# A change to a kernel

A Trainium2 kernel in Tile. Each change is traced through the code before it is run; then its result is given, and at the end why.

## The inputs

From the reference program:

~~~python
D_MODEL = 2048
BATCH = 1
SEQ = 256
DEPTH = 2
GRID_W = 64
CTX_LEN = 256
EPS = 1e-6
NA_HEADS = 8
NA_HEAD_DIM = 128
WIN_R = 8
WIN_C = 16
MLA_HEADS = 8
MLA_Q_RANK = 512
MLA_KV_RANK = 512
MLA_NOPE_DIM = 128
MLA_ROPE_DIM = 64
MLA_V_DIM = 128
MLA_SCALE = (MLA_NOPE_DIM + MLA_ROPE_DIM) ** -0.5
Q_BLOCK = 128
ROPE_BASE = 10000.0
DN_QK_HEADS = 16
DN_V_HEADS = 32
DN_K_DIM = 128
DN_V_DIM = 128
CONV_K = 5
CHUNK = 64
NA_WIDTH = NA_HEADS * NA_HEAD_DIM
MLA_WIDTH = MLA_HEADS * MLA_V_DIM
AB_MIX_WIDTH = NA_WIDTH + MLA_WIDTH
AB_SPLITS = (NA_WIDTH, NA_WIDTH, NA_WIDTH, MLA_Q_RANK, MLA_KV_RANK, MLA_ROPE_DIM, AB_MIX_WIDTH)
AB_IN_WIDTH = sum(AB_SPLITS)
DN_QK_WIDTH = DN_QK_HEADS * DN_K_DIM
DN_MIX_WIDTH = DN_V_HEADS * DN_V_DIM
DN_CONV_WIDTH = 2 * DN_QK_WIDTH + DN_MIX_WIDTH
DN_SPLITS = (DN_CONV_WIDTH, DN_MIX_WIDTH, 2 * DN_V_HEADS, 2 * DN_V_HEADS)
DN_IN_WIDTH = sum(DN_SPLITS)
F32 = jnp.float32
kernel_name = 'hybrid_na_mla_gdn_prefix_trunk'
def setup_inputs(seed: int = 0) -> dict:
    key = jax.random.key(seed)
    ks = iter(jax.random.split(key, 32))
    nrm = lambda shape, scale: jax.random.normal(next(ks), shape, F32) * scale
    ne, no = (DEPTH + 1) // 2, DEPTH // 2
    d = D_MODEL
    dt = jnp.exp(jax.random.uniform(next(ks), (no, 2, DN_V_HEADS), F32, minval=float(np.log(1e-3)), maxval=float(np.log(1e-1))))
    return {
        'x': nrm((BATCH, SEQ, d), 1.0),
        'c': nrm((BATCH, d), 1.0),
        'ctx': nrm((BATCH, CTX_LEN, d), 1.0),
        'c_ctx': nrm((d,), 1.0),
        'ab_w_mod': nrm((ne, d, 3 * d), d ** -0.5),
        'ab_b_mod': nrm((ne, 3 * d), 0.02),
        'ab_norm': 1.0 + nrm((ne, d), 0.1),
        'ab_w_in': nrm((ne, d, AB_IN_WIDTH), d ** -0.5),
        'ab_rpb': nrm((ne, NA_HEADS, 2 * WIN_R - 1, 2 * WIN_C - 1), 0.5),
        'ab_q_norm': 1.0 + nrm((ne, MLA_Q_RANK), 0.1),
        'ab_w_qb': nrm((ne, MLA_Q_RANK, MLA_HEADS * (MLA_NOPE_DIM + MLA_ROPE_DIM)), MLA_Q_RANK ** -0.5),
        'ab_kv_norm': 1.0 + nrm((ne, MLA_KV_RANK), 0.1),
        'ab_w_kvb': nrm((ne, MLA_KV_RANK, MLA_HEADS * (MLA_NOPE_DIM + MLA_V_DIM)), MLA_KV_RANK ** -0.5),
        'ab_w_out': nrm((ne, AB_MIX_WIDTH, d), AB_MIX_WIDTH ** -0.5),
        'dn_w_mod': nrm((no, d, 3 * d), d ** -0.5),
        'dn_b_mod': nrm((no, 3 * d), 0.02),
        'dn_norm': 1.0 + nrm((no, d), 0.1),
        'dn_w_in': nrm((no, d, DN_IN_WIDTH), d ** -0.5),
        'dn_conv': nrm((no, CONV_K, DN_CONV_WIDTH), CONV_K ** -0.5),
        'dn_a_log': jnp.log(jax.random.uniform(next(ks), (no, 2, DN_V_HEADS), F32, minval=1.0, maxval=16.0)),
        'dn_dt_bias': dt + jnp.log(-jnp.expm1(-dt)),
        'dn_o_norm': 1.0 + nrm((no, DN_V_DIM), 0.1),
        'dn_w_out': nrm((no, DN_MIX_WIDTH, d), DN_MIX_WIDTH ** -0.5),
        'final_norm': 1.0 + nrm((d,), 0.1),
    }
def setup_inputs(seed=0):
    import zlib
    import numpy as np
    out = dict(_drawn_inputs(seed))
    spreads = {}
    factors = {'ab_b_mod': 3.918,
     'ab_q_norm': 8.0,
     'ab_kv_norm': 4.017,
     'ab_rpb': 3.858,
     'dn_b_mod': 4.105}
    for name, (base, spread) in spreads.items():
        noise = np.random.default_rng([zlib.crc32(name.encode()), seed]).standard_normal(out[name].shape)
        drawn = base * np.exp(spread * noise) if base else spread * noise
        out[name] = __import__('jax').numpy.asarray(drawn.astype(out[name].dtype))
    for name, factor in factors.items():
        out[name] = (out[name] * factor).astype(out[name].dtype)
    return out
~~~

## The kernel

This version passes the check below. Parts that the changes do not touch are left out, as marked.

~~~python
import math
from contextlib import ExitStack, nullcontext
import concourse.bass as bass
import concourse.tile as tile
from concourse import mybir
from concourse._compat import with_exitstack
F32 = mybir.dt.float32
F32R = mybir.dt.float32r
AF = mybir.ActivationFunctionType
ALU = mybir.AluOpType
AX = mybir.AxisListType
PSUM = bass.MemoryType.PSUM
# ... lines 13 to 15 left out
T = 512
EPS = 1e-6
NA_SCALE = 128 ** -0.5
MLA_SCALE = 192 ** -0.5
NEG = -1.0e30
@with_exitstack
def trunk_kernel(ctx: ExitStack, tc: tile.TileContext, g):
    nc = tc.nc
    V, A, PE, P = nc.vector, nc.scalar, nc.tensor, nc.gpsimd
    const = ctx.enter_context(tc.tile_pool(name="const", bufs=1))
    wp = ctx.enter_context(tc.tile_pool(name="wp", bufs=2))
# ... lines 27 to 31 left out
    def scratch(name, shape):
        return dram.tile(shape, F32, name=name, tag=name)
    def cst(name, shape, src=None):
# ... lines 35 to 39 left out
    ident = cst("ident", [128, 128], g["ident"])
    ones = cst("ones", [128, 128])
# ... lines 42 to 55 left out
    def load_raw(src, n=1024):
# ... lines 57 to 59 left out
    def split(raw, m=1024):
        hi = wp.tile([128, 1024], F32R, name="whi", tag="whi", bufs=3)
        lo = wp.tile([128, 1024], F32R, name="wlo", tag="wlo", bufs=3)
# ... lines 63 to 65 left out
    def load_split(src, n=2048):
        return [split(load_raw(src[:, c:min(n, c + 1024)], min(1024, n - c)), min(1024, n - c))
                for c in range(0, n, 1024)]
    def dense(ps, w, off, kt, xh, xl, k0=0, sl=slice(0, T), first=True, last=True):
# ... lines 70 to 77 left out
    def dense2(ps, w, off, kt, x, k0=0, first=True, last=True):
# ... lines 79 to 98 left out
    def adaln(l, ps, pm, tp, order, bufs=3, after=None):
        wm, bmod, gain = ((g["ab_wm"], ab_bmod, ab_gain), (g["dn_wm"], dn_bmod, dn_gain))[l]
        for f0, n in order:
            ch, m = f0 // 4, 128 * n
            pmod = ps.tile([128, 512], F32, name="pmod", tag=pm[0], bufs=1)
            for kg in range(4):
                src = wm[ch, kg].rearrange("p (q c) -> p q c", q=4)[:, :, f0 % 4 * 128:f0 % 4 * 128 + m]
# ... lines 106 to 129 left out
            if 16 <= f0 < 32:
                f = slice(f0 - 16, f0 - 16 + n)
                V.tensor_scalar(Am[l][:, f, :], md, 1.0, None, op0=ALU.add)
                V.tensor_tensor(Am[l][:, f, :], Am[l][:, f, :], gain[:, f].unsqueeze(2).broadcast_to([128, n, 2]),
                                op=ALU.mult)
            yield
    def adaln_lanes(l, ps, pm, tp, chunks, after=None):
        wm, bmod, gain = ((g["ab_wm"], ab_bmod, ab_gain), (g["dn_wm"], dn_bmod, dn_gain))[l]
        for ch in chunks:
            acc = tp.tile([128, 2, 512], F32, name="lacc", tag="lacc", bufs=1)
            for kg in range(4):
                for i in range(2):
                    raw = tp.tile([128, 2, 512], F32, name="mraw", tag="mraw", bufs=3)
                    with tc.issue_after(after) if after else nullcontext():
                        nc.sync.dma_start(raw, wm[ch, kg].rearrange("p (q c) -> p q c", q=4)[:, 2 * i:2 * i + 2])
                    for q in range(2):
                        k = 4 * kg + 2 * i + q
                        for s in range(2):
                            if k == 0:
                                V.tensor_scalar(acc[:, s], raw[:, q], cond[:, k, s:s + 1], None, op0=ALU.mult)
                            else:
                                V.scalar_tensor_tensor(acc[:, s], raw[:, q], cond[:, k, s:s + 1], acc[:, s],
                                                       op0=ALU.mult, op1=ALU.add)
# ... lines 153 to 155 left out
            for j in range(4):
                for s in range(2):
                    PE.matmul(pt[:, j, s:s + 1], acc[:, s, j * 128:j * 128 + 128], ones[:, 0:1], start=True, stop=True)
            f = slice(4 * ch, 4 * ch + 4)
            md = mods[l][:, f]
            V.tensor_tensor(md, pt, bmod[:, f].unsqueeze(2).broadcast_to([128, 4, 2]), op=ALU.add)
            if 4 <= ch < 8:
                f = slice(4 * ch - 16, 4 * ch - 12)
                V.tensor_scalar(Am[l][:, f], md, 1.0, None, op0=ALU.add)
                V.tensor_tensor(Am[l][:, f], Am[l][:, f], gain[:, f].unsqueeze(2).broadcast_to([128, 4, 2]), op=ALU.mult)
# ... lines 166 to 170 left out
    def rstd_bcast(squares, nb, dim, ps, tag, tp, sq_tag="sq"):
        ss = ps.tile([128, 4], F32, name="ss", tag=tag, bufs=1)
        for tb in range(nb):
            for i, t in enumerate(squares[tb]):
                PE.matmul(ss[:, tb:tb + 1], t, ones[:, 0:1], start=i == 0, stop=i == len(squares[tb]) - 1)
        ms = tp.tile([128, 4], F32, name="ms", tag="ms")
        V.tensor_scalar(ms[:, :nb], ss[:, :nb], 1.0 / dim, EPS, op0=ALU.mult, op1=ALU.add)
        rs = tp.tile([128, 4], F32, name="rs", tag="rs")
        P.tensor_tensor(rs[:, :nb], ms[:, :nb], half[:, :nb], op=ALU.pow)
        dg = tp.tile([128, 4, 128], F32, name="dg", tag=sq_tag)
        rb = ps.tile([128, 512], F32, name="rb", tag=tag, bufs=1)
        for tb in range(nb):
            V.tensor_scalar(dg[:, tb], ident, rs[:, tb:tb + 1], None, op0=ALU.mult)
            PE.matmul(rb[:, tb * 128:(tb + 1) * 128], ones, dg[:, tb], start=True, stop=True)
# ... lines 185 to 187 left out
    def add_squares(acc, srcs, first, tp, n=T, sq_tag="sq", last=False):
# ... lines 189 to 195 left out
    def modulate(l, src, rb, hh, hl, tp, ks=range(KT)):
        for k in ks:
            h = tp.tile([128, T], F32, name="mh", tag="mh", bufs=3)
            for s in range(2):
                sl = slice(s * S, (s + 1) * S)
                shift = mods[l][:, k, s:s + 1]
                V.scalar_tensor_tensor(h[:, sl], src(k, s), Am[l][:, k, s:s + 1], rb[:, sl], op0=ALU.mult, op1=ALU.mult)
                A.activation(hh[:, k, sl], h[:, sl], AF.Identity, bias=shift)
                if k % 3 == 2:
                    V.scalar_tensor_tensor(hl[:, k, sl], h[:, sl], shift, hh[:, k, sl].bitcast(F32),
                                           op0=ALU.add, op1=ALU.subtract)
                else:
                    A.activation(h[:, sl], h[:, sl], AF.Identity, bias=shift)
            if k % 3 != 2:
                P.tensor_tensor(hl[:, k], h, hh[:, k].bitcast(F32), op=ALU.subtract)
# ... lines 211 to 214 left out
    x1d = scratch("x1d", [128, KT, S])
# ... lines 216 to 222 left out
    with tc.tile_pool(name="s0", bufs=2) as tp, tc.tile_pool(name="s0p", bufs=1, space=PSUM) as ps:
# ... lines 224 to 226 left out
        for j in range(0, KT, 4):
            for x, src in xs:
                nc.sync.dma_start(x[:, j:j + 4], src[:, j:j + 4])
        xq = tp.tile([128, 6, 4, S], F32, name="xq", tag="zs", bufs=1)
        sums = [xq[:, 0], xq[:, 1]]
        for j in range(0, KT, 4):
            for i, (x, _) in enumerate(xs):
                sq = xq[:, i if j == 0 else 2 + (j // 2 + i) % 4]
                A.activation(sq, x[:, j:j + 4], AF.Square)
                if j > 0:
                    V.tensor_tensor(sums[i], sums[i], sq, op=ALU.add)
        for t in sums:
            V.tensor_tensor(t[:, 0:2], t[:, 0:2], t[:, 2:4], op=ALU.add)
            V.tensor_tensor(t[:, 0], t[:, 0], t[:, 1], op=ALU.add)
        rb = rstd_bcast([b for t in sums for b in blocks_of(t[:, 0], n=S)], 4, D, ps, "pz3", tp)
# ... lines 242 to 255 left out
        for j, (k0, n) in enumerate(GROUPS):
            ahead = mods_of(j + 1) if j < end else iter(())
            for i in range(0, NS, 2):
# ... lines 259 to 262 left out
                for e in range(2):
                    if not own and j == 0:
                        A.copy(zs[:, i + e - NP], p[e])
# ... lines 266 to 275 left out
    with tc.tile_pool(name="ab", bufs=2, reuse_waits="tile") as tp, \
            tc.tile_pool(name="abp", bufs=2, space=PSUM, reuse_waits="tile") as ps:
        u, last_mm = NS, None
        mr = tc.alloc_tile_pool(name="mr", bufs=2)
        def later(pool, parts, after=None):
            for l, chunks, lanes in parts:
                if lanes:
                    yield from adaln_lanes(l, ps, "pm", pool, chunks, after)
                else:
                    yield from adaln(l, ps, ("pm", "pm"), pool, [(4 * ch, 4) for ch in chunks], after=after)
        ahead, pace = later(mr, ((0, range(8, 12), 1), (1, (0, 1), 1))), 1
        def unit(xh, xl, src=None):
            nonlocal u, last_mm
            if src is None:
                src = wab[u]
                u += 1
            p = mm_tile()
            for c in range(0, 2048, 1024):
                last_mm = dense(p, load_split(src[:, c:c + 1024], 1024), 0, 8, xh, xl, k0=c // 128, first=c == 0, last=c > 0)
# ... lines 295 to 300 left out
        def parts(src, name, n=T, scale=1.0, pool=None, bufs=1):
            t = (pool or tp).tile([128, 2, n], F32R, name=name, tag=name, bufs=bufs)
            both(t[:, 0], t[:, 1], src, scale)
            return t
        def both(hi, lo, src, scale=1.0):
            if scale == 1.0:
                A.copy(hi, src)
                V.tensor_tensor(lo, src, hi.bitcast(F32), op=ALU.subtract)
            else:
                A.mul(hi, src, scale)
                V.scalar_tensor_tensor(lo, src, scale, hi.bitcast(F32), op0=ALU.mult, op1=ALU.subtract)
        def product(ps, a, b, first, last):
            for i, (x, y) in enumerate(((0, 0), (0, 1), (1, 0))):
                PE.matmul(ps, a(x), b(y), start=first and i == 0, stop=last and i == 2)
        def attend(qT, kT, vT, h, bias=None, rope=None):
            pv = ps.tile([128, 4, 128], F32, name="pv", tag="tr", bufs=TR)
            for b in range(4):
                PE.transpose(pv[:, b], vT[:, b * 128:(b + 1) * 128], ident)
            vt = parts(pv.rearrange("p b d -> p (b d)"), "vt")
            po = ps.tile([128, T], F32, name="po", tag="st", bufs=1)
            for s in range(2):
                nk = 4 if s == 0 else 2
                c0 = 0 if s == 0 else S
                N = nk * 128
                PT = tp.tile([128, 2, 4, S], F32R, name="PT", tag="PT", bufs=1)
                for qb in range(2):
                    q0 = s * S + qb * 128
                    sp = ps.tile([128, T], F32, name="sp", tag="sp")
                    product(sp[:, :N], lambda i: qT[:, i, q0:q0 + 128], lambda i: kT[:, i, c0:T], True, rope is None)
                    if rope is not None:
                        qr, kr = rope
                        product(sp[:, :N], lambda i: qr[i][:, q0:q0 + 128], lambda i: kr[i][:, c0:T], False, True)
                    if s == 0 and bias is not None:
                        V.tensor_tensor(sp[:, :S], sp[:, :S], bias[:, qb], op=ALU.add)
                    mx = tp.tile([128, 1], F32, name="mx", tag="mx")
                    V.tensor_reduce(mx, sp[:, :N], axis=AX.X, op=ALU.max, negate=True)
                    pr = tp.tile([128, T], F32, name="pr", tag="pr")
                    sm = tp.tile([128, 1], F32, name="sm", tag="sm")
                    A.activation(pr[:, :N], sp[:, :N], AF.Exp, bias=mx, accum_out=sm)
                    rc = tp.tile([128, 1], F32, name="rc", tag="rc")
                    V.reciprocal(rc, sm)
                    V.tensor_scalar(pr[:, :N], pr[:, :N], rc, None, op0=ALU.mult)
                    pt = ps.tile([128, 4, 128], F32, name="pt", tag="tr", bufs=TR)
                    for b in range(nk):
                        PE.transpose(pt[:, b], pr[:, b * 128:(b + 1) * 128], ident)
                    qs = slice(qb * 128, (qb + 1) * 128)
                    both(PT[:, 0, :nk, qs], PT[:, 1, :nk, qs], pt[:, :nk])
                for b in range(nk):
                    c = (b if s == 0 else 2 + b) * 128
                    product(po[:, s * S:(s + 1) * S], lambda i: vt[:, i, c:c + 128], lambda i: PT[:, i, b],
                            b == 0, b == nk - 1)
                V.tensor_tensor(go[s][:, h], po[:, s * S:(s + 1) * S], go[s][:, h], op=ALU.mult)
        def keep(p, name):
            t = tp.tile([128, T], F32, name=name, tag=name, bufs=1)
            A.copy(t, p)
            return t
        def na_head(h):
            bias = tp.tile([128, 2, S], F32, name="bias", tag="bias")
            nc.sync.dma_start(bias, g["rpb"][h])
            qT = parts(unit(hh, hl), "qT", scale=NA_SCALE)
# ... lines 361 to 363 left out
        for h in range(7):
            attend(*na_head(h))
# ... lines 366 to 372 left out
        for i in range(2):
            qacc = rbl2[:, i]
            for j in range(4 * i, 4 * i + 4):
                A.copy(craw[:, j], unit(hh, hl))
                sq = add_squares(qacc, (craw[:, j],), j == 4 * i, tp, last=j == 4 * i + 3)
            rb = rstd_bcast(blocks_of(qacc, sq), 4, 512, ps, "pm", tp)
            V.tensor_copy(qacc, rb)
            rbl.append(qacc)
        krp = unit(hh, hl)
# ... lines 382 to 388 stand in the diff
            else:
                A.mul(out, p, scale)
            pp = ps.tile([128, S], F32, name="pp", tag="tr", bufs=TR)
            PE.matmul(pp, perm, out[:, :S], start=True, stop=True)
            t = tp.tile([128, S], F32, name="rtmp", tag="mtmp")
# ... lines 394 to 402 stand in the diff
        for i, gain in enumerate((q_gain, kv_gain)):
            for k in range(4):
                j = 4 * i + k
                V.scalar_tensor_tensor(craw[:, j], craw[:, j], gain[:, k:k + 1], rbl[i], op0=ALU.mult, op1=ALU.mult)
                A.copy(ch[:, j], craw[:, j])
                V.tensor_tensor(ch[:, 8 + j], craw[:, j], ch[:, j].bitcast(F32), op=ALU.subtract)
# ... lines 409 to 420 stand in the diff
            for j, (k0, name, sc) in enumerate(((0, "qT", MLA_SCALE), (4, "kT", 1.0), (4, "vT", 1.0))):
# ... lines 422 to 430 stand in the diff
        gx = parts_tile("gx")
        gh, gl = gx[:, 0], gx[:, 1]
        for k in range(KT):
            for s in range(2):
                sl = slice(s * S, (s + 1) * S)
                A.copy(gh[:, k, sl], go[s][:, k])
                V.tensor_tensor(gl[:, k, sl], go[s][:, k], gh[:, k, sl].bitcast(F32), op=ALU.subtract)
        x1 = [abx.tile([128, KT, S], F32, name="x1A", tag="xA"), abx.tile([128, KT, S], F32, name="x1B", tag="xB")]
        qacc = tp.tile([128, T], F32, name="qacc", tag="rope", bufs=1)
        for j in range(KT):
# ... lines 441 to 446 left out
            for s in range(2):
                sl = slice(s * S, (s + 1) * S)
                V.scalar_tensor_tensor(x1[s][:, j], p[:, sl], mods[0][:, 32 + j, s:s + 1], xr[:, sl],
                                       op0=ALU.mult, op1=ALU.add)
# ... lines 451 to 458 left out
        modulate(1, lambda k, s: x1[s][:, k], rb, hh, hl, tp)
        steps(ahead)
        mr.release()
    abx.release()
    dnp = ctx.enter_context(tc.tile_pool(name="dnp", bufs=1, reuse_waits="tile"))
    def dcst(name, shape, src=None):
        t = dnp.tile(shape, F32, name=name, tag=name)
# ... lines 466 to 473 stand in the diff
    egm = dcst("egm", [128, 2, 128])
    eglb = dcst("eglb", [128, 2, 2, 128])
    DW = g["dn_w"]
    U_BA, U_K, U_Q, U_Z, U_V = 0, 1, 17, 33, 65
    spk = [scratch(f"spk{i}", [128, 768]) for i in range(16)]
    spt = [scratch(f"spt{i}", [128, 1024]) for i in range(16)]
# ... lines 480 to 485 stand in the diff
        n = sl.stop - sl.start
        dense(p[:, :n], w, 0, KT, hh, hl, sl=sl)
        return p[:, :n]
    turn = {}
    def alt(name, shape):
        turn[name] = 1 - turn.get(name, 1)
        return vp.tile(shape, F32, name=name, tag=f"{name}{turn[name]}", bufs=1)
    def conv_begin(p, ch, out, x):
        x = x[:, :p.shape[-1]]
        A.copy(x, p)
        A.activation(out, p, AF.Copy, scale=taps[:, ch, 2:3])
        return x
    def conv_taps(x, ch, out, which):
        p3 = x.rearrange("p (s t) -> p s t", t=S)
        o3 = out.rearrange("p (s t) -> p s t", t=S)
        for t in which:
            d = t - 2
            i0, i1 = max(0, -d), S - max(0, d)
            V.scalar_tensor_tensor(o3[:, :, i0:i1], p3[:, :, i0 + d:i1 + d], taps[:, ch, t:t + 1], o3[:, :, i0:i1],
                                   op0=ALU.mult, op1=ALU.add)
    def pair(t):
        return slice(0, 4, 3) if t == 0 else slice(1, 3)
    def tile_act(dst, src, func, halves):
        for st in range(dst.shape[-1] // 128):
            d, c = dst[:, st * 128:(st + 1) * 128], src[:, st // 2 * S:st // 2 * S + S]
# ... lines 511 to 516 left out
    def by_pair(dst, src):
        A.copy(dst.rearrange("p s (h b i) -> p s b h i", h=2, b=2), src.rearrange("p s (b h i) -> p s b h i", b=2, h=2))
    def by_chunk(dst, src):
        for b in range(2):
            for h in range(2):
                nc.sync.dma_start(dst[64 * h + 32 * b:64 * h + 32 * b + 32], src[quad(b, h)])
    def quad(b, h):
        q = 2 * b + h
        return slice(32 * q, 32 * q + 32)
    FULL, XS = slice(0, T), slice(0, S)
    vp = ctx.enter_context(tc.tile_pool(name="vp", bufs=2, reuse_waits="tile"))
    def conv_silu(u, sl, ch, halves):
        return conv_of(dunit(u, sl), ch, halves)
    def conv_of(p, ch, halves):
        n = p.shape[-1]
        acc = vp.tile([128, T], F32, name="acc", tag="acc")[:, :n]
        conv_taps(conv_begin(p, ch, acc, alt("cin", [128, T])), ch, acc, (1, 3, 0, 4))
# ... lines 534 to 537 left out
    def project(u, p):
        for i in range(p.shape[-1] // 128):
            x = x_of[u].rearrange("p (c i) -> p c i", c=4)[:, pair(i % 2)]
            V.scalar_tensor_tensor(x, p[:, i * 128:i * 128 + 128].rearrange("p (h i) -> p h i", h=2),
                                   mods[1][:, 32 + u, 0:1], x, op0=ALU.mult, op1=ALU.add)
    with tc.tile_pool(name="dn", bufs=2, reuse_waits="tile") as tp, \
            tc.tile_pool(name="dnps", bufs=2, space=PSUM, reuse_waits="tile") as ps:
        gst = tp.tile([128, 2, 16, 4, 2], F32, name="gst", tag="QKm", bufs=1)
        km = tp.tile([128, 1024], F32, name="km", tag="kq0", bufs=1)
        bst = km[:, 0:256].rearrange("p (u a k s h) -> p u a k s h", u=8, a=2, k=2, s=4)
# ... lines 548 to 557 stand in the diff
        t2 = tp.tile([128, T], F32, name="t2", tag="rhs")
        nea = tp.tile([128, 1], F32, name="nea", tag="nea", bufs=1)
        hi = slice(64, 128)
        A.activation(bg[:64], p[:64], AF.Sigmoid)
        A.activation(t1[hi], p[hi], AF.Identity, bias=ad[hi, 1:2])
        A.activation(t2[hi], t1[hi], AF.Abs)
        A.activation(t2[hi], t2[hi], AF.Exp, scale=-1.0)
        A.activation(t2[hi], t2[hi], AF.Ln, bias=1.0)
        V.scalar_tensor_tensor(t1[hi], t1[hi], 0.0, t2[hi], op0=ALU.max, op1=ALU.add)
        A.activation(nea[hi], ad[hi, 0:1], AF.Exp)
        V.tensor_scalar(bg[hi], t1[hi], nea[hi], -1.0, op0=ALU.mult, op1=ALU.mult)
        pb = ps.tile([128, 4, 128], F32, name="pb", tag="ks")
        bgp = alt("ac2", [128, T])
        tile_act(bgp, bg, AF.Copy, True)
        for st in range(4):
            PE.transpose(pb[:, st], bgp[:, st * 128:(st + 1) * 128], ident)
        for d in range(2):
            V.tensor_copy(gst[:, d], pb[:, :, 64 + 32 * d:96 + 32 * d].rearrange("p s (k h) -> p k s h", h=2))
            bs = pb[:, :, 32 * d:32 * d + 32].rearrange("p s (u k h) -> p k u s h", k=2, h=2)
# ... lines 577 to 585 stand in the diff
                PE.matmul(pg[:, i], l, gfl[:, d], start=True, stop=True)
            for h in range(2):
                a = (d + h) % 2
                r = slice(64 * h, 64 * h + 64)
                A.activation(neg[r, a], pg[r, 0], AF.Exp)
                A.activation(egm[r, a], pg[r, 1], AF.Exp)
                A.activation(eglb[:, a, h], pg[:, 2 + h], AF.Exp)
        V.tensor_scalar(neg, neg, -1.0, None, op0=ALU.mult)
        NTs = {}
        def head(kh):
            sg, k2 = kh // 2, kh % 2
            nrm = tp.tile([128, 4], F32, name="nrm", tag="nrm")
# ... lines 598 to 603 stand in the diff
                PE.transpose(pt[:, st], ack[:, st * 128:(st + 1) * 128], ident)
            junk = tp.tile([128, 128], F32, name="junk", tag="qtok", bufs=1)
            for st in range(4):
                A.activation(junk, pt[:, st], AF.Square, accum_out=nrm[:, st:st + 1])
            acq = conv_of(pq, kh, False)
            sq = km[:, 512:768].rearrange("p (s t) -> p s t", s=2)
            A.activation(sq.rearrange("p s t -> p (s t)"), acq, AF.Square)
            yield
            ss = ps.tile([128, 2], F32, name="qss", tag="tr", bufs=1)
            for st in range(2):
                PE.matmul(ss[:, st:st + 1], sq[:, st], ones[:, 0:1], start=True, stop=True)
            V.tensor_scalar(qeps[:, kh], ss, 128 * EPS, 128 * EPS * EPS, op0=ALU.mult, op1=ALU.add)
            sp = tp.tile([128, 1792], F32, name="sp", tag="sp", bufs=1)
            kq = sp[:, 0:768].rearrange("p (s t) -> p s t", s=6)
            ktok = sp[:, 768:1280].rearrange("p (s t) -> p s t", s=4)
            AT = sp[:, 1280:1792].rearrange("p (a t h i) -> p a t h i", a=2, t=2, h=2)
            ak = ack.rearrange("p (s t) -> p s t", s=4)
            by_pair(kq[:, 0:2], ak[:, 0:2])
            by_pair(kq[:, 4:6], ak[:, 2:4])
            A.copy(kq[:, 2:4], acq.rearrange("p (s t) -> p s t", s=2))
            A.copy(ktok, pt)
            P.tensor_tensor(nrm, nrm, epsv, op=ALU.add)
# ... lines 626 to 641 stand in the diff
            kk = ps.tile([128, 4, 128], F32, name="kk", tag="kk", bufs=1)
            for st in range(4):
                kt = st if st < 2 else st + 2
                for b in range(2):
                    for h in range(2):
                        r, c, m = quad(b, h), slice(64 * h + 32 * b, 64 * h + 32 * b + 32), slice(64 * h, 64 * h + 64)
# ... lines 648 to 661 stand in the diff
            by_chunk(spt[kh], sp[:, 768:1792])
        def inverse(sg):
            NTu = NTs[sg].rearrange("p a k s h i -> p (a k s h) i")
            U = tp.tile([128, 2, 32, 64], F32, name="U", tag="U", bufs=1)
            X = tp.tile([128, 32, 32], F32, name="X", tag="X", bufs=1)
            L = tp.tile([128, 32, 32], F32, name="L", tag="L", bufs=1)
            P.memset(U[64:128, 0, 0:16, 0:32], 0.0)
            P.memset(U[0:64, 1, 16:32, 32:64], 0.0)
            for b in range(2):
                r = slice(64 * b, 64 * b + 64)
# ... lines 672 to 674 left out
            V.tensor_tensor(bt, bst[:, sg].rearrange("p a k s h -> p a (k s) h"),
                            kinv[:, 2 * sg:2 * sg + 2].rearrange("p k s -> p (k s)").unsqueeze(1).unsqueeze(3)
                            .broadcast_to([128, 2, 8, 2]), op=ALU.mult)
            bv = tp.tile([128, 32], F32, name="bv", tag="bv", bufs=1)
            V.transpose(bv, bt.rearrange("p a c h -> p (a c h)"))
            P.memset(X, 0.0)
            P.memset(X.rearrange("p i j -> p (i j)")[:, 0:1024:33], 1.0)
            for k in range(31):
                rows, cols = slice(k + 1, 32), slice(0, k + 1)
                n, m = 31 - k, k + 1
                o = tp.tile([128, 16 * 16], F32, name="outer", tag="outer")[:, :n * m].rearrange("p (n m) -> p n m", n=n)
                V.scalar_tensor_tensor(o, L[:, rows, k:k + 1].broadcast_to([128, n, m]), bv[:, k:k + 1],
                                       X[:, k:k + 1, cols].broadcast_to([128, n, m]), op0=ALU.mult, op1=ALU.mult)
                V.tensor_tensor(X[:, rows, cols], X[:, rows, cols], o, op=ALU.subtract)
                yield
            (V if sg == 7 else P).tensor_tensor(X, X, bv.unsqueeze(2).broadcast_to([128, 32, 32]), op=ALU.mult)
            for b in range(2):
                r, c = slice(64 * b, 64 * b + 64), slice(32 * b, 32 * b + 32)
                V.transpose(U[r, 0, :, c].rearrange("p u i -> p i u"), X[r])
                yield
                V.transpose(U[r, 1, :, c].rearrange("p u j -> p j u"), X[r].rearrange("p i j -> p j i"))
                yield
            lo, hi = slice(0, 32), slice(32, 64)
            def left(d):
                px = ps.tile([128, 16, 32], F32, name="px", tag="xu")
                for u in range(16):
                    for h in range(2):
                        r1, r2 = quad(0, h), quad(1, h)
                        PE.matmul(px[r2, u], NTu[r1, 16 * d + u, hi], U[r1, 1, 16 * d + u, lo], start=True, stop=True,
# ... lines 704 to 711 left out
            pu = [ps.tile([128, 16, 32], F32, name="pu", tag="xu") for _ in range(2)]
            for u in range(16):
                for d in range(2):
                    for h in range(2):
                        r2 = quad(1, h)
                        out = quad(0, h) if d == 0 else r2
                        ab = Xs[d][r2, u], U[r2, 0, 16 * d + u, hi]
                        PE.matmul(pu[d][out, u], ab[d], ab[1 - d], start=True, stop=True,
                                  tile_position=(r2.start, out.start))
            for d in range(2):
                out, off = (slice(0, 64), hi) if d == 0 else (slice(64, 128), lo)
                A.copy(U[out, d, 16 * d:16 * d + 16, off], pu[d][out])
# ... lines 724 to 761 left out
        def v_store(kh, j, pv):
            for st, t in enumerate(v_of[kh]):
                for i in range(2):
                    A.activation(t[:, i, j], pv[:, 2 * st + i], AF.Copy, scale=vnorm[:, kh, 2 * st + i:2 * st + i + 1])
        def values(kh):
            v_tiles(kh)
            for j in range(2):
                ac2 = conv_silu(U_V + 2 * kh + j, FULL, 32 + 2 * kh + j, False)
                pv = ps.tile([128, 4, 128], F32, name="pvv", tag="tr", bufs=1)
                for st in range(4):
                    PE.transpose(pv[:, st], ac2[:, st * 128:(st + 1) * 128], ident)
# ... lines 773 to 810 left out
        for n, tag, size in (("b", "NT0", 2048), ("c", "NT1", 2048), ("e", "U", 4096), ("f", "sp", 1792), ("g", "kq0", 1024),
# ... lines 812 to 815 left out
        for t in ubc + ubx + ab:
            P.memset(t, 0.0)
        zb = [ubx, ubc, ab]
        kq = [pair_of((("g", 0), ("g", 1)), [4, 128]),
              [tp.tile([128, 2, 128], F32, name="kq1", tag=t, bufs=1) for t in ("QKm", "qtok")]]
# ... lines 821 to 830 left out
        ksp = tp.tile([128, 2, 2, 2, 128], F32R, name="ksp", tag="X", bufs=1)
        vns = pair_of((("f", 6), ("h", 0)), [2, 128])
        def blocks(dst, src):
            nc.sync.dma_start(dst[0:64, :, :, 0:64], src[0:64])
            for a in range(2):
                nc.sync.dma_start(dst[64:128, a, :, 64:128], src[64:128, 1 - a])
# ... lines 837 to 851 left out
        def split_keys(o):
            h, l = ksp[:, o.s, 0], ksp[:, o.s, 1]
            A.copy(h, o.kt)
            P.tensor_tensor(l, o.kt, h.bitcast(F32), op=ALU.subtract)
        def step(o, n):
# ... lines 857 to 864 left out
            pks = ps.tile([128, 4, 128], F32, name="pks", tag=("xu", "kk")[s], bufs=2 - s)
            if not first:
                for i in range(2 - s):
                    for h in range(2):
                        r = slice(64 * h, 64 * h + 64)
                        PE.matmul(pks[r, 2 * i:2 * i + 2], o.kq[:, 2 * i + t, r], St[:, (h + a) % 2],
                                  start=True, stop=True, tile_position=(0, r.start))
                R = Rs[s]
                for e in range(2):
                    V.scalar_tensor_tensor(R[:, e], pks[:, e], neg[:, a, u0 + e:u0 + e + 1], o.v[:, t, e],
                                           op0=ALU.mult, op1=ALU.add)
            if s == 0 and n < 2:
                for e in range(2):
                    A.activation(o.ot[:, t, e], pks[:, 2 + e], AF.Copy, scale=neg[:, a, u0 + e:u0 + e + 1])
            yield
            ptr = ps.tile([128, 4, 128], F32, name="ptr", tag="ks")
            for e in range(2):
                PE.matmul(ptr[:, e], o.ub[:, a, t * 2 + e], R[:, e], start=True, stop=True)
            if not last:
                vs = vss[s]
                for e in range(2):
                    A.activation(vs[0][:, e], ptr[:, e], AF.Copy, scale=egm[:, a, u0 + e:u0 + e + 1])
            if s == 0:
                vn = vns[n % 2]
                A.copy(vn, ptr[:, 0:2])
            if not last:
                for e in range(2):
                    V.scalar_tensor_tensor(vs[1][:, e], ptr[:, e], egm[:, a, u0 + e:u0 + e + 1],
                                           vs[0][:, e].bitcast(F32), op0=ALU.mult, op1=ALU.subtract)
            yield
            if not last:
                p0 = pks[:, 2:4] if s == 1 else ps.tile([128, 2, 128], F32, name="psu", tag="xu")
                psu = [p0, ptr[:, 2:4]]
                for i, (x, y) in enumerate(((0, 0), (0, 1), (1, 0))):
                    for h in range(2):
                        r = slice(64 * h, 64 * h + 64)
                        PE.matmul(psu[h].rearrange("p h v -> p (h v)"), ksp[r, s, x, t],
                                  vs[y][r].rearrange("p h v -> p (h v)"), start=i == 0, stop=i == 2,
                                  tile_position=(64 * h, 0))
                for h in range(2):
                    d = (h + a) % 2
                    if first:
                        A.copy(St[:, d], psu[h])
                    else:
                        for e in range(2):
                            V.scalar_tensor_tensor(St[:, d, e], St[:, d, e], eglb[:, a, h, u0 + e:u0 + e + 1],
                                                   psu[h][:, e], op0=ALU.mult, op1=ALU.add)
# ... lines 912 to 954 left out
        def hi():
            j = len(wt)
            if j < len(W):
# ... lines 958 to 960 left out
                A.copy(h, raws[j])
                wt.append([h])
        def lo():
            j = len(wt) - 1
            if len(wt[j]) == 1:
                h = wt[j][0]
                w = wp.tile([128, 1024], F32R, name="wlo", tag="wlo", bufs=3)
                V.tensor_tensor(w, raws[j], h.bitcast(F32), op=ALU.subtract)
# ... lines 969 to 982 left out
        def value_unit(q):
            o = Unit()
            o.kh, o.j = 1 + q // 2, q % 2
            o.ch = 32 + 2 * o.kh + o.j
# ... lines 987 to 997 left out
        def gate(k, n, go=None):
# ... lines 999 to 1001 left out
            A.copy(gh[:, k:k + n], go)
            P.tensor_tensor(gl[:, k:k + n], go, gh[:, k:k + n].bitcast(F32), op=ALU.subtract)
# ... lines 1004 to 1026 left out
        order = tc.manual_schedule(engines={mybir.EngineType.PE, mybir.EngineType.DVE, mybir.EngineType.Activation})
        order.__enter__()
        hi(), lo()
# ... lines 1030 to 1034 left out
        for st in range(-2, 64 + LAG):
# ... lines 1036 to 1051 left out
            X = step(xs[j], m) if j >= 0 else nothing()
# ... lines 1053 to 1062 left out
            if prev is not None and st % 2 == 0:
                acc = vp.tile([128, T], F32, name="acc", tag="acc")
                x = conv_begin(prev.p, prev.ch, acc, vp.tile([128, T], F32, name="cin", tag="cin0", bufs=1))
# ... lines 1066 to 1070 left out
            take(X, 1)
            take(C, 1)
            hi()
            take(dn, cut[0])
            if prev is not None and st % 2 == 0:
                conv_taps(x, prev.ch, acc, (1, 3))
            if not vals:
                lo()
            if m < 2:
                take(fins, 1)
            take(X, 1)
            take(C, 1)
            if prev is not None and st % 2 == 1:
                pv = ps.tile([128, 4, 128], F32, name="pvv", tag="tr", bufs=1)
                for b in range(4):
                    PE.transpose(pv[:, b], ac2[:, b * 128:(b + 1) * 128], ident)
# ... lines 1087 to 1090 left out
            if not vals:
                hi()
            take(dn, cut[1])
            lo()
            take(X, 1)
            take(C, 1)
            take(dn, cut[2])
            take(X, 1)
            if x is not None and prev is not None and st % 2 == 0:
                conv_taps(x, prev.ch, acc, (0, 4))
# ... lines 1101 to 1121 left out
        for u in [v for e in range(KT - NE) for v in (e, NE + e)]:
            k0 = 24 if u < NE else 0
            w = load_split(g["dn_wo"][u][:, 128 * k0:], 4096 - 128 * k0)
            p = mm_tile() if i % 2 else ps.tile([128, T], F32, name="mm2", tag="ks")
# ... lines 1126 to 1135 left out
        for u in range(0, KT, 2):
            x = xp_of[u // 2]
            V.tensor_tensor(x, x, rb[:, :S].unsqueeze(1).broadcast_to([128, 2, S]), op=ALU.mult)
            (nc.sync, nc.scalar)[u // 2 % 2].dma_start(g["out"][:, u:u + 2], x)
def _layout(inputs):
    import numpy as np
    f = lambda n: np.ascontiguousarray(np.asarray(inputs[n]))
    r = {}
    def fm(a):
        return np.ascontiguousarray(a.T.reshape(-1, 128, a.shape[0]).transpose(1, 0, 2))
    def units(w, kt=None):
        K, C = w.shape
        return np.ascontiguousarray(w.reshape(K // 128, 128, C // 128, 128).transpose(2, 1, 0, 3)).reshape(C // 128, 128, K)
# ... lines 1149 to 1151 left out
    cond = np.empty((128, KT, 2), np.float32)
# ... lines 1153 to 1155 left out
    r["vecs"] = np.ascontiguousarray(np.concatenate(
        [vec(f("ab_norm")[0]), vec(f("dn_norm")[0]), vec(f("final_norm")), vec(f("ab_q_norm")[0]),
         vec(f("ab_kv_norm")[0]), vec(f("ab_b_mod")[0]), vec(f("dn_b_mod")[0]), vec(f("dn_o_norm")[0])], 1))
    for l, n in (("ab_wm", "ab_w_mod"), ("dn_wm", "dn_w_mod")):
        w = f(n)[0].reshape(4, 4, 128, 12, 512)
        r[l] = np.ascontiguousarray(w.transpose(3, 0, 2, 1, 4)).reshape(12, 4, 128, 2048)
    w = f("ab_w_in")[0]
    o = np.cumsum([0, 1024, 1024, 1024, 512, 512, 64, 2048])
    na = np.arange(3072).reshape(3, 8, 128).transpose(1, 0, 2).reshape(-1)
    kr = np.arange(o[5], o[6])
    cols = np.concatenate([np.arange(o[6], o[7]), na[:2688], np.arange(o[3], o[5]), kr, kr, na[2688:]])
    r["ab_w"] = units(w[:, cols])
    wq = f("ab_w_qb")[0].reshape(512, 8, 192)
    wkv = f("ab_w_kvb")[0].reshape(512, 8, 256)
    r["ab_wqr"] = np.ascontiguousarray(units(wq[:, :, 128:].reshape(512, 512)).transpose(1, 0, 2)).reshape(128, 2048)
    wb = np.concatenate([wq[:, :, :128], wkv], 2).reshape(512, 8 * 384)
    r["ab_wb"] = np.ascontiguousarray(units(wb).reshape(8, 3, 128, 512).transpose(0, 2, 1, 3)).reshape(8, 128, 1536)
    r["ab_wo"] = units(f("ab_w_out")[0])
    t = np.arange(256)
    row, col = t // 64, t % 64
    c0 = np.clip(col - 8, 0, 48)
# ... lines 1177 to 1180 left out
    rpp = np.concatenate([rp.reshape(8, -1), np.full((8, 1), NEG, np.float32)], 1)
    idx = np.where(inside, dr * 31 + np.clip(dc, 0, 30), 15 * 31)
    r["rpb"] = np.ascontiguousarray(rpp[:, idx].reshape(8, 2, 128, 256).transpose(0, 2, 1, 3))
    r["ident"] = np.eye(128, dtype=np.float32)
    p = np.arange(128)
    d = p % 64
    inv = (np.float32(10000.0) ** (-np.arange(16, dtype=np.float32) / np.float32(16))).astype(np.float32)
    pos = np.where((d < 32)[:, None], row[None, :], col[None, :]).astype(np.float32)
    ang = (pos * inv[d % 16][:, None]).astype(np.float32)
    sgn = np.where(d % 32 < 16, -1, 1).astype(np.float32)[:, None]
    perm = np.zeros((128, 128), np.float32)
    perm[p ^ 16, p] = 1
    r["ropet"] = np.concatenate([np.cos(ang).astype(np.float32), np.sin(ang).astype(np.float32) * sgn, perm], 1)
    w = f("dn_w_in")[0]
    cols = np.concatenate([np.arange(12288, 12416), np.arange(2048, 4096), np.arange(0, 2048),
                           np.arange(8192, 12288), np.arange(4096, 8192)])
    r["dn_w"] = units(w[:, cols])
    r["taps"] = np.ascontiguousarray(f("dn_conv")[0].reshape(5, 64, 128).transpose(2, 1, 0))
    ad = np.zeros((128, 2), np.float32)
    ad[64:, 0] = f("dn_a_log")[0].reshape(-1)
    ad[64:, 1] = f("dn_dt_bias")[0].reshape(-1)
    r["ad"] = ad
    r["dn_wo"] = units(f("dn_w_out")[0])
    p, j = np.arange(128)[:, None], np.arange(128)[None, :]
    h = lambda n: n % 64 // 32
    t = lambda n: n // 64 * 32 + n % 32
    hj, tj = j // 64, j % 64
    c = np.arange(64)[None, :]
# ... lines 1209 to 1217 stand in the diff
    import concourse.tile as _tile
    nc = _bacc.Bacc("TRN2", target_bir_lowering=False, num_devices=1)
    g = {n: nc.dram_tensor(n, a.shape, F32, kind="ExternalInput").ap() for n, a in arrays.items()}
    g["out"] = nc.dram_tensor("out", (128, KT, S), F32, kind="ExternalOutput").ap()
    with _tile.TileContext(nc, schedule_with_timeline_sim=True) as tc:
        trunk_kernel(tc, g)
    return nc
def kernel(**inputs):
    import numpy as np
# ... lines 1227 to 1230 left out
    o = np.asarray(r.results[0]["out"])
    return np.ascontiguousarray(o.transpose(2, 1, 0)).reshape(1, S, D)
~~~

## The check

Each version is built for the chip and then run in the instruction-level simulator with its race detector on. The run must end, and the outputs must be finite and agree with the reference within bounds. A version can fail by a data race, a semaphore race, a deadlock, NaN or inf, wrong values, a read of memory that it has not written, or a refusal by the build. The simulator fills memory that was never written with NaN and refuses most reads of bytes that still belong to an earlier tile. Tile gives a tile its slot at its first write; tiles of one tag take their slots in the order in which the code first writes them, while other ready work may be reordered; a deadlock over slots is found when the kernel is built.

## Change 1, to the kernel above

~~~diff
--- before.py
+++ after.py
@@ -382,7 +382,7 @@
         rt = tp.tile([128, 2 * S + 128], F32, name="ropet", tag="ropet", bufs=1)
         nc.scalar.dma_start(rt, g["ropet"])
         cosT, sinT, perm = rt[:, :S], rt[:, S:2 * S], rt[:, 2 * S:]
-        def roped(p, hi, lo, scale):
+        def roped(p, scale, parts_of):
             out = tp.tile([128, T], F32, name="rope", tag="rope", bufs=1)
             if scale == 1.0:
                 A.copy(out, p)
@@ -394,9 +394,10 @@
             V.tensor_tensor(t, pp, sinT, op=ALU.mult)
             V.tensor_tensor(out[:, :S], out[:, :S], cosT, op=ALU.mult)
             V.tensor_tensor(out[:, :S], out[:, :S], t, op=ALU.add)
-            both(hi, lo, out)
+            for r, hi, lo in parts_of:
+                both(hi, lo, out[r])
         kr = tp.tile([128, 2, T], F32R, name="kr", tag="kr", bufs=1)
-        roped(krp, kr[:, 0], kr[:, 1], 1.0)
+        roped(krp, 1.0, [(slice(0, 128), kr[:, 0], kr[:, 1])])
         na7 = na_head(7)
         cx = parts_tile("cx")
         ch, qr = cx[:, 0], cx[:, 1]
@@ -409,12 +410,16 @@
         cr.release()
         mr = tc.alloc_tile_pool(name="mr2", bufs=2, reuse_waits="tile")
         ahead = later(mr, ((1, (2, 3, 8), 0),))
+        rows = slice(0, 64), slice(64, 128)
         attend(*na7)
         w = load_split(g["ab_wqr"])
         for j in range(4):
             p = mm_tile()
             dense(p, w, j * 512, 4, ch, ch[:, 8:])
-            roped(p, qr[:, j], qr[:, 4 + j], MLA_SCALE)
+            for e in range(2):
+                A.activation(qr[rows[1 - e], 4 * j + 2 * e:4 * j + 2 * e + 2],
+                             ones[rows[1 - e], 0:1].unsqueeze(2).broadcast_to([64, 2, T]), AF.Copy, scale=0.0)
+            roped(p, MLA_SCALE, [(rows[e], *[qr[rows[e], 4 * j + 2 * e + i] for i in range(2)]) for e in range(2)])
         for h in range(8):
             w = load_split(g["ab_wb"][h], 1536)
             o = []
@@ -422,9 +427,8 @@
                 p = mm_tile()
                 last_mm = dense(p, w, j * 512, 4, ch, ch[:, 8:], k0)
                 o.append(keep(p, name) if name == "vT" else parts(p, name, scale=sc))
-            r = slice(64 * (h % 2), 64 * (h % 2) + 64)
             steps(ahead, 1)
-            attend(*o, 8 + h, None, ([qr[r, 4 * i + h // 2] for i in range(2)], [kr[r, i] for i in range(2)]))
+            attend(*o, 8 + h, None, ([qr[:, 2 * h + i] for i in range(2)], [kr[:, i] for i in range(2)]))
         steps(ahead)
         steps(later(mr, ((1, (9,), 0),), last_mm))
         pace = 0
@@ -466,8 +470,8 @@
         if src is not None:
             nc.sync.dma_start(t, src)
         return t
-    incl = dcst("incl", [128, 3, 64], g["dnc"][:, 1152:1344].rearrange("p (a n) -> p a n", a=3))
-    seg = dnp.tile([128, 3, 128], F32R, name="seg", tag="seg")
+    side = dnp.tile([128, 3, 64], F32R, name="side", tag="side")
+    idr = dnp.tile([128, 128], F32R, name="idr", tag="idr")
     taps = dcst("taps", [128, 64, 5], g["taps"])
     ad = dcst("ad", [128, 2], g["ad"])
     neg = dcst("neg", [128, 2, 128])
@@ -480,6 +484,7 @@
     spu = [scratch(f"spu{i}", [128, 2, 16, 64]) for i in range(8)]
     spz = [scratch(f"spz{i}", [128, 2, S]) for i in range(16)]
     god = scratch("god", [128, 28, S])
+    sums = [scratch(f"sums{d}", [128, 256]) for d in range(2)]
     def dunit(u, sl):
         w = load_split(DW[u])
         p = mm_tile()
@@ -548,10 +553,12 @@
         kinv, knorm = [km[:, c:c + 64].rearrange("p (k s) -> p k s", s=4) for c in (256, 320)]
         vnorm = tp.tile([128, 16, 4], F32, name="vnorm", tag="vnorm", bufs=1)
         qeps = tp.tile([128, 16, 2], F32, name="qeps", tag="qeps", bufs=1)
-        ch = tp.tile([128, 1792], F32, name="cumh", tag="sp", bufs=1)[:, :1152].rearrange("p (a n) -> p a n", a=9)
-        nc.sync.dma_start(ch, g["dnc"][:, 0:1152].rearrange("p (a n) -> p a n", a=9))
+        cons = tp.tile([128, 1792], F32, name="cons", tag="sp", bufs=1)[:, :1600]
+        nc.sync.dma_start(cons, g["dnc"])
+        ch = cons[:, 0:768].rearrange("p (a n) -> p a n", a=6)
         cum, rest, hones = ch[:, 0:2], ch[:, 2:4], ch[:, 4:6]
-        A.copy(seg, ch[:, 6:9])
+        A.copy(side, cons[:, 768:960].rearrange("p (a n) -> p a n", a=3))
+        A.copy(idr, ident)
         p = dunit(U_BA, FULL)
         bg = vp.tile([128, T], F32, name="bg", tag="acc")
         t1 = vp.tile([128, T], F32, name="t1", tag="acc")
@@ -577,9 +584,26 @@
             for k in range(2):
                 V.tensor_copy(bst[:, :, d, k], bs[:, k])
         gfl = gst.rearrange("p a k s h -> p a (k s h)")
-        ghl = [tp.tile([128, 2, 128], F32R, name=f"ghl{i}", tag=f"ghl{i}", bufs=1) for i in range(2)]
-        A.copy(ghl[0], gfl)
-        V.tensor_tensor(ghl[1], gfl, ghl[0].bitcast(F32), op=ALU.subtract)
+        pgt = ps.tile([128, 2, 128], F32, name="pgt", tag="ks")
+        for d in range(2):
+            PE.matmul(pgt[:, d], gfl[:, d], cum[:, d], start=True, stop=True)
+        gts = tp.tile([128, 2, 2, 128], F32R, name="gts", tag="X", bufs=1)
+        gcol = [tp.tile([128, 8, 64], F32R, name=f"gcol{d}", tag="rhs") for d in range(2)]
+        grow = [tp.tile([128, 2, 128], F32R, name=f"grow{d}", tag=f"ghl{d}", bufs=1) for d in range(2)]
+        for d in range(2):
+            A.copy(gts[:, d, 0], pgt[:, d])
+            V.tensor_tensor(gts[:, d, 1], pgt[:, d], gts[:, d, 0].bitcast(F32), op=ALU.subtract)
+            nc.sync.dma_start(sums[d], gts[:, d].bitcast(F32).rearrange("p x n -> p (x n)"))
+            A.copy(gcol[d].rearrange("p u i -> p (u i)"), cons[:, 960:1472])
+            for e in range(2):
+                A.copy(grow[d][:, e], cons[:, 1472:1600])
+        def load_sums(kh):
+            for d in range(2):
+                src = sums[d][8 * kh:8 * kh + 8]
+                for h in range(2):
+                    nc.sync.dma_start(grow[d][32:48, kh % 2].bitcast(F32).rearrange("r (b h i) -> r h b i", b=2, h=2)[:, h],
+                                      src.rearrange("u (x h b i) -> (u x) h b i", x=2, h=2, b=2)[:, h])
+                nc.sync.dma_start(gcol[d][0:4].bitcast(F32), src.rearrange("u (r i) -> r u i", r=4))
         for d in range(2):
             pg = ps.tile([128, 4, 128], F32, name="pg", tag="ks")
             for i, l in enumerate((cum[:, d], rest[:, d], hones[:, 0], hones[:, 1])):
@@ -598,6 +622,7 @@
             DTs = []
             ack = conv_silu(U_K + kh, FULL, 16 + kh, True)
             yield
+            load_sums(kh)
             pq = dunit(U_Q + kh, XS)
             pt = ps.tile([128, 4, 128], F32, name="ptk", tag="ks")
             for st in range(4):
@@ -626,16 +651,12 @@
             P.tensor_tensor(knorm[:, kh], nrm, root, op=ALU.pow)
             V.reciprocal(kinv[:, kh], nrm)
             for d, c, n in ((0, 0, 4), (1, 2, 4), (1, 1, 2)):
-                pd = ps.tile([128, 512], F32, name="pd", tag="xu")[:, :128 * n]
-                for i in range(2):
-                    rhs = tp.tile([128, 8, 64], F32R, name="rhs", tag="rhs")[:, :2 * n]
-                    sh = [128, 2 * n, 64]
-                    P.tensor_tensor(rhs, ghl[i].bitcast(F32)[:, d, kh * 8:kh * 8 + 2 * n].unsqueeze(2).broadcast_to(sh),
-                                    incl[:, c].unsqueeze(1).broadcast_to(sh), op=ALU.mult)
-                    PE.matmul(pd, seg[:, c], rhs.rearrange("p u i -> p (u i)"), start=i == 0, stop=i == 1)
+                pd = ps.tile([128, 512], F32, name="pd", tag="xu")[:, :128 * n].rearrange("p (u i) -> p u i", i=64)
+                PE.matmul(pd, idr, side[:, c].unsqueeze(1).broadcast_to([128, 2 * n, 64]), start=True, stop=False)
+                PE.matmul(pd, grow[d][:, kh % 2], gcol[d][:, :2 * n], start=False, stop=True)
                 DTs.append(tp.tile([128, n, 2, 64], F32, name="DT", tag="DT") if n == 4 else
                            tp.tile([128, n, 2, 64], F32, name="DTo", tag="DTo", bufs=1))
-                A.activation(DTs[-1].rearrange("p s h i -> p (s h i)"), pd, AF.Exp)
+                A.activation(DTs[-1].rearrange("p s h i -> p (s h) i"), pd, AF.Exp, scale=-1.0 if c == 2 else 1.0)
             yield
             if k2 == 0:
                 NTs[sg] = tp.tile([128, 2, 2, 4, 2, 64], F32, name="NT", tag=f"NT{sg % 3}", bufs=1)
@@ -648,14 +669,10 @@
                         mv = kq[:, kt:kt + 3:2, m] if st < 2 else kq[:, kt:kt + 1, m]
                         PE.matmul(kk[r, st, 0:128 if st < 2 else 64], kq[:, kt, c], mv, start=True, stop=True,
                                   tile_position=(0, r.start))
-            QKm = tp.tile([128, 2, 2, 64], F32, name="QKm", tag="QKm", bufs=1)
-            for d in range(2):
-                V.tensor_tensor(QKm[:, d], kk[:, 0:2, 64:128], incl[:, d].unsqueeze(1).broadcast_to([128, 2, 64]),
-                                op=ALU.mult)
             for d in range(2):
                 V.tensor_tensor(NTs[sg][:, d, k2], DTs[d], kk[:, :, 0:64].unsqueeze(2).broadcast_to([128, 4, 2, 64]),
                                 op=ALU.mult)
-                V.tensor_tensor(AT[:, d], DTs[2 * d][:, 0:2], QKm[:, d].unsqueeze(2).broadcast_to([128, 2, 2, 64]),
+                V.tensor_tensor(AT[:, d], DTs[2 * d][:, 0:2], kk[:, 0:2, 64:128].unsqueeze(2).broadcast_to([128, 2, 2, 64]),
                                 op=ALU.mult)
                 yield
             nc.sync.dma_start(spk[kh], sp[:, 0:768])
@@ -1209,9 +1226,12 @@
     cum = [(h(p) == hj) & m for m in (t(p) <= tj, t(p) >= tj)]
     rest = [(h(p) == hj) & m for m in (t(p) > tj, t(p) < tj)]
     hon = [np.broadcast_to(h(p) == e, (128, 128)) for e in range(2)]
-    seg = [(h(p) == h(j)) & m for m in (t(p) > t(j), t(p) < t(j), t(p) >= t(j))]
-    inc = [t(p) <= c, t(p) >= c, t(p) < c]
-    r["dnc"] = np.concatenate([m.astype(np.float32) for m in cum + rest + hon + seg + inc], 1)
+    far = np.float32(1e30)
+    side = [np.where(t(p) > c, -far, 0), np.where(t(p) < c, -far, 0), np.where(t(p) > c, far, 0)]
+    u = np.arange(512)[None, :] // 64
+    cols = np.where((p >= 32) & (p < 48) & ((p - 32) // 2 == u), -1, 0)
+    rows = (p < 4) & (h(j) == p % 2)
+    r["dnc"] = np.concatenate([m.astype(np.float32) for m in cum + rest + hon + side + [cols, rows]], 1)
     return r
 def _program(arrays):
     import concourse.bacc as _bacc
~~~

### Trace

1. The diff, hunk by hunk.
 - `roped` takes `parts_of`, a list of (rows, hi, lo), and calls `both(hi, lo, out[r])` for each. `kr` passes one entry covering all rows.
 - `qr` goes from 8 used slots to 16. Each head has a hi and a lo slot, with an activation writing zeros into the other 64 rows.
 - `attend` gets full-height `qr[:, 2 * h + i]` and `kr[:, i]`.
 - `incl` and `seg` go. `side` [128,3,64] and `idr` [128,128] come, both F32R.
 - DRAM scratch `sums` is added, two of [128,256].
 - `cons` (tag "sp") loads the whole of `dnc`.
 - `ghl` gives way to `pgt` (PSUM "ks"), `gts` (tag "X"), `gcol` (tag "rhs"), `grow` (tags "ghl0" and "ghl1") and `load_sums`.
 - `pd` becomes one identity matmul plus one difference matmul; the Exp may take scale -1.
 - `QKm` is removed and `AT` reads `kk` directly.
 - `_layout` builds a new `dnc`.

2. Rope slots. For j=0, e=0, rows 0:64 of slots 0 and 1 get data, and rows 64:128 of slots 0:2 get zeros. For j=3, e=1, rows 64:128 of slots 14 and 15 get data, and rows 0:64 of 14:16 get zeros. Head h reads slots 2h and 2h+1, and 2h = 4j+2e with j=h//2, e=h%2. Is there a slot 15? The line of `parts_tile` is left out. `gh[:, k, sl]` for k up to KT-1 on the same helper's result shows 16, and `ch[:, 8 + j]` with j=7 reaches 15 on `cx` itself.

3. Is the full-height product right? `cols` in `_layout` holds `kr, kr`, so both halves of `krp` carry the same 64 rope rows and all of `kr` is finite. Zero rows of `qr` contribute nothing; the other half gives the old K=64 product. Every byte read has a writer: 64 rows from `both`, 64 from the activation. The zero source `ones[rows, 0:1].unsqueeze(2)` is [64,1,1], broadcast to [64,2,T], and 0.0 times 1 is 0. Both SBUF inputs of the subtraction in `both` start on the same partition, 0 or 64, so the two-quadrant VectorE hazard does not arise.

4. Width of `dnc`: cum 256, rest 256, hon 256, making 768; side 192, making 960; cols 512, making 1472; rows 128, making 1600. `cons[:, 960:1472]` and `cons[:, 1472:1600]` match, and 1600 fits the 1792 of tag "sp". The next "sp" tile is `sp` in `head`. By then the last readers of `cons` have been written: the `pg` matmuls and the copies into `side`, `gcol` and `grow`. `load_sums` does not read `cons`.

5. `pgt`: `gfl[:, d]` as stationary puts column k*8+s*2+h on the output partition, and `cum[:, d]` gives output column 64*hj+tj. So `sums[d]` row 8kh+u holds prefix (d=0) or suffix (d=1) sums, 128 hi then 128 lo. Both matmuls start and stop in one bank on disjoint columns; `first_mm` clears bits and not data, as the Trainium skill's PSUM page states, so the first result survives.

6. `load_sums`, kh=0. For `gcol[d][0:4]`, r = 2x + chunk half, giving [4,8,64] on both sides. For `grow` rows 32:48, row 32+2u+x comes from `(u x)` with strides 256 and 128, which merge. Source position 64h+32b+i goes to 64b+32h+i, the partition order of `h(p)` and `t(p)`. kh=15 takes rows 120:128, inside the 128; `kh % 2` = 1 is the second half of `grow`.

7. The second matmul by hand. Rows 0..3: grow is 1 where h(m)==r%2, so the sum over hi and lo is G[h(m),u,i]. Rows 32..47: gcol is -1 where (p-32)//2==u, so this subtracts G[h(m),u,t(m)]. Rows 4..31 and 48..127 are zero in both, written by the A.copy calls. So `pd` = side + G[i] - G[t(m)].

8. Against the old sums.
 - c=0: old sum over t(m)<k<=i equals G[i]-G[m]; the mask is t(p)>c.
 - c=1, suffix: old sum over i<=k<t(m) equals S[i]-S[m]; the mask is t(p)<c.
 - c=2: old sum over t(m)<=k<i equals S[m]-S[i], the negative of `pd`, and scale -1 with +far masks t(p)>c.
 Unmasked exponents are at most about zero, so Exp cannot overflow; masked ones are near -1e30 and give 0. Identity zeros times 1e30 stay 0, so nothing becomes NaN.

9. `DTs` used to be 1 outside the triangle and is now 0. Does anything need the 1? `AT` was multiplied by incl masks t<=c and t>=c, the same triangles for `DTs[0]` and `DTs[2]`, diagonal kept. `NT` was unmasked there and held meaningless `kk` values. `inverse` uses `L[:, rows, k:k + 1]` strictly below the diagonal and `NTu[r1, 16 * d + u, hi]`, where t<32<=i, unmasked in both directions. The lines that load L are left out; the old outside values carried no decay, so zeros lose nothing.

10. Precision: the difference of two sums replaces a direct sum. Hi and lo in F32R are multiplied by exactly 1 or -1 and added in fp32. With sums of some hundreds, the error is of order 1e-5 to 1e-4 in the exponent, small relative error in the decay.

11. Could `gcol`, single-buffered across heads, be overwritten early? Tile orders each DMA write after the reads traced before it. Stale or future data would need the driver to emit head kh+1's `load_sums` before head kh's `pd`; that driver is left out. `sp`, bufs=1, spans `head` to `by_chunk`, which suits heads run in succession. For the DRAM round trip, `sums` is a Tile scratch, so the completion wait the DMA page requires is generated.

12. Slots. "rhs" has two bufs: `t2`, then `gcol[0]`, then `gcol[1]` after `t2`'s last read, which precedes in code. The old `rhs` tiles in `head` are gone, so no printed tile asks for a third slot while both `gcol` live. "X": `gts` 2 KiB is done after its DMA, before `inverse` writes `X`. "QKm": `gst` only, then `kq1`. Space shrinks in `dnp` (2304 to 1280 bytes).

13. Operand legality. `side` broadcast with step 0 is a moving operand of up to 512 columns and `pd` is one bank. F32R pairs with F32R. `AT` has one PSUM input, `kk`. The DMAs bitcast their SBUF end to F32, and `sums` is F32 already, so no cast occurs on the sync queue. DMA-written F32 bytes are read as F32R; they were rounded when `gts` was written. Whether the builder wants the last writer typed F32R, the Trainium skill does not say.

14. Weighing: no step reached a fault. The riskiest new access is the `gcol`/`grow` refill through DRAM, closed by Tile's tracking of `sums` and the index maps of step 6. Remaining doubt is a builder rule on F32R writers, and the unseen driver. The forecast is a pass.

Verdict before the run: it passes the check (chance of passing: 76 in 100).

### Result

The version passed the check. It also gave the right result on a Trainium2 chip.

## Why change 1 passed

A near version produced NaN or inf:

~~~text
NonfiniteError: dt.float32@pd_13970_set:[[512, 128], [1, 512]]_acted has 882 nonfinite elements, 1.3458251953125%
~~~

From that version to this one:

~~~diff
--- before.py
+++ after.py
@@ -592,8 +592,6 @@
         grow = [tp.tile([128, 2, 128], F32R, name=f"grow{d}", tag=f"ghl{d}", bufs=1) for d in range(2)]
         for d in range(2):
-            g_in = pgt[:, d].rearrange("p (b h i) -> p b h i", b=2, h=2)
-            g_hl = [gts[:, d, x].rearrange("p (h b i) -> p b h i", b=2, h=2) for x in range(2)]
-            A.copy(g_hl[0], g_in)
-            V.tensor_tensor(g_hl[1], g_in, g_hl[0].bitcast(F32), op=ALU.subtract)
+            A.copy(gts[:, d, 0], pgt[:, d])
+            V.tensor_tensor(gts[:, d, 1], pgt[:, d], gts[:, d, 0].bitcast(F32), op=ALU.subtract)
             nc.sync.dma_start(sums[d], gts[:, d].bitcast(F32).rearrange("p x n -> p (x n)"))
             A.copy(gcol[d].rearrange("p u i -> p (u i)"), cons[:, 960:1472])
~~~

The change replaces direct segment sums by differences of prefix or suffix sums, `pd` = `side` + G[i] - G[t(m)]. It holds only if every stored sum lies at the position that both refills assume.

In `_layout`, `hj, tj = j // 64, j % 64`, so `pgt` columns are already chunk-major, in (h b i) order. `A.copy(gts[:, d, 0], pgt[:, d])` keeps that order. `load_sums` reads `(x h b i)` for `grow`, turning it into the (b h i) partition order, and `r=4` rows of 64 for `gcol`. Unmasked exponents are then sums of non-positive gates, and `side` sends the rest to about -1e30.

The near version read `pgt` as `(b h i)` and wrote `(h b i)`, permuting columns that needed no permuting. Chunk 0's second half then held chunk 1's first half, and the reverse. Differences inside one chunk mixed two running sums, so an unmasked exponent could be large and positive.

The message names the Exp result of `pd`: 882 of 512 × 128 = 65536 elements, 1.3458%. Overflow to inf is the likely form, since it does not tell inf from NaN. The deciding rule, that the stored order must match the order read, comes from the code.

The trace in hindsight. The forecast was right. Step 5 decided it, with "output column 64*hj+tj", and step 6 followed that order through both refills; step 8 drew the bound "at most about zero", which the near version broke. 

Step 10's "some hundreds" is a guess at magnitude; the result settles only that the error stays within the check. Step 9 rested on the left-out lines that load `L`, and step 11 on the left-out driver of `head`. The pass settles, for this version, the single `gcol` refill, the slots of "rhs" and the builder's acceptance of DMA-written F32R bytes from step 13.

To carry over. When sums are stored through DRAM and read back under a different index order, write out the column order at the producer and at each reader. Then check that every unmasked difference entering an Exp keeps its sign.
